# A change to a kernel

A Trainium2 kernel in raw Bass. Each change is traced through the code before it is run; then its result is given, and at the end why.

## The inputs

From the reference program:

~~~python
D_MODEL = 1024
BATCH = 1
SEQ = 512
DEPTH = 1
CHUNK = 64
ROPE_THETA = 10000.0
RMS_EPS = 1e-6
NEG_INF = -1e30
A_HEADS = 8
A_HEAD_DIM = 64
A_WIDTH = A_HEADS * A_HEAD_DIM
IDX_HEADS = 8
IDX_DIM = 64
IDX_ROPE_DIM = 32
TOPK_MAX = 256
SPARSE_Q_BLOCK = 32
B_HEADS = 8
B_NOPE_DIM = 64
B_ROPE_DIM = 32
B_QK_DIM = B_NOPE_DIM + B_ROPE_DIM
B_V_DIM = 64
B_WIDTH = B_HEADS * B_V_DIM
Q_LORA = 384
KV_LORA = 256
DENSE_Q_BLOCK = 128
D_MIX = A_WIDTH + B_WIDTH
IN_SPLITS = (A_WIDTH, A_WIDTH, A_WIDTH, A_WIDTH, IDX_HEADS * IDX_DIM, IDX_DIM, IDX_HEADS,
             Q_LORA, KV_LORA, B_ROPE_DIM, B_WIDTH)
D_IN = 4 * A_WIDTH + IDX_HEADS * IDX_DIM + IDX_DIM + IDX_HEADS + Q_LORA + KV_LORA + B_ROPE_DIM + B_WIDTH
DEPTH_2 = 4
N_MIXERS = 3
BLOCK = 128
N_BUCKETS = 32
MAX_DISTANCE = 128
N_BIAS_CH = 16
DA_HEADS = 8
DA_QK_DIM = 64
DA_V_DIM = 2 * DA_QK_DIM
SB_HEADS = 16
SB_DIM = D_MODEL // SB_HEADS
SW_Q_HEADS = 16
SW_KV_HEADS = 4
SW_DIM = 64
SW_WINDOW = 128
D_FF = 2752
def setup_inputs(seed=0):
    out = dict(first_inputs(seed))
    for name, value in second_inputs(seed + 1).items():
        if name != "x":
            out[name + "_2"] = value
    return out
def setup_inputs(seed=0):
    import zlib
    import numpy as np
    out = dict(_drawn_inputs(seed))
    spreads = {}
    factors = {'norm_gain': 3.956,
     'a_q_norm': 8.0,
     'a_k_norm': 8.0,
     'b_q_latent_norm': 8.0,
     'b_kv_latent_norm': 8.0,
     'b_q_norm': 8.0,
     'b_k_norm': 8.0,
     'sw_sinks_2': 64.0,
     'rel_bias_2': 2.798,
     'attn_norm_2': 8.0,
     'ffn_norm_2': 8.0,
     'da_lambda_2': 8.0,
     'da_subln_2': 8.0,
     'sw_w_qkv_2': 5.435,
     'ffn_conv_b_2': 8.0}
    for name, (base, spread) in spreads.items():
        noise = np.random.default_rng([zlib.crc32(name.encode()), seed]).standard_normal(out[name].shape)
        drawn = base * np.exp(spread * noise) if base else spread * noise
        out[name] = __import__('jax').numpy.asarray(drawn.astype(out[name].dtype))
    for name, factor in factors.items():
        out[name] = (out[name] * factor).astype(out[name].dtype)
    return out
~~~

## The kernel

This version passes the check below. Parts that the changes do not touch are left out, as marked.

~~~python
from contextlib import ExitStack
from itertools import chain as joined
import math
import numpy as np
import concourse.bass as bass
from concourse import mybir
F32 = mybir.dt.float32
F32R = mybir.dt.float32r
ALU = mybir.AluOpType
ACT = mybir.ActivationFunctionType
AX = mybir.AxisListType
P = 128
S = 512
D = 1024
KT = D // P
TT = S // P
# ... lines 17 to 26 left out
N_LAYERS = 4
# ... lines 28 to 30 left out
DOWN_K = (8, 8, 6)
# ... lines 32 to 37 left out
RESULT = (slice(0, 4), slice(4, 6), slice(6, 8))
TOEP = 640
BLOCK_OFF = (0, 128, 384, 768)
PACKED = 1280
BAND_OFF = (0, 128, 384, 640)
CAUSAL_W = [P * (i + 1) for i in range(TT)]
TURN_BASE = (0, 512, 1024, 896)
CAUSAL_TURN = [[(BLOCK_OFF[i] + P * k, TURN_BASE[k] + P * (i - k)) for k in range(i + 1)] for i in range(TT)]
BAND = [(P * max(i - 1, 0), P * min(i + 1, 2)) for i in range(TT)]
# ... lines 47 to 49 left out
MIXER = ("diff", "stick", "window", "diff")
C_NORM0 = 0
C_ATTN = C_NORM0 + KT
C_FFN = C_ATTN + N_LAYERS * KT
C_FINAL = C_FFN + N_LAYERS * KT
# ... lines 55 to 58 left out
N_COLS = C_CONV + N_LAYERS * F_TILES * 8
# ... lines 60 to 68 left out
class Stage:
    def __init__(self, base, totals):
        self.base, self.totals = base, totals
    def at(self, name, k):
        return self.base.get(name, 0) + k
    def after(self, **signals):
        return Stage({**self.base, **{k: self.base.get(k, 0) + v for k, v in signals.items()}}, self.totals)
    def slot(self, name, k, n):
        return (self.base.get(name, 0) + k) % n
# ... lines 78 to 85 left out
def pair_units():
# ... lines 87 to 91 left out
    return {u: n for n, u in enumerate(order)}
# ... lines 93 to 96 left out
GATE_UNITS = {u: n for n, u in enumerate(GATES)}
# ... lines 98 to 101 left out
def some_after(table, unit, first=0):
    done = first + sum(table[:unit])
    return range(done, done + table[unit])
ROOTS = {"q_latent": (0, 0, TT), "q_b": (1, 0, 32), "kv_latent": (2, 32, TT), "k_b": (3, 32, 32),
         "k_a": (4, 0, 32), "q_a": (5, 32, 32)}
TILES = KT
# ... lines 108 to 114 stand in the diff
WINDOW_Q_UNIT = [2, 3] + [t + 4 for t in range(2, TILES)]
WINDOW_V_UNIT = 5
HI_AT = {"diff": {3: (0, 1), 4: (1, 0), 5: (1, 2), 6: (2, 1), 7: (3, 0), 8: (3, 2), 9: (4, 1), 10: (5, 0),
                  11: (5, 2), 12: (6, 1), 13: (7, 0), 14: (8, 0)}}
HI_AT["stick"] = {**HI_AT["diff"], 14: (8, 1)}
HI_AT["window"] = {4: (0, 1), 5: (1, 2), 6: (4, 0), 7: (6, 0), 8: (7, 2)}
def plan_stages():
    def residual(parts):
        return {"piece": 4 * parts, "unit_ready": 8, "unit_taken": 8, "part_used": 4 * (parts - 1),
                "sq_ready": KT, "sq_added": KT - 1, "xh_ready": KT, "xl_ready": KT}
    def last_residual(parts):
        return {"piece": 4 * parts, "unit_ready": 9, "unit_taken": 9, "part_used": 3 * (parts - 1),
                "sq_ready": KT + 1, "sq_added": KT, "gained": KT + 1}
    def linear(pieces, units, **extra):
        return {"piece": pieces, "unit_ready": units, "unit_taken": units, **extra}
    def mix(mixer):
        n = len(PIECES_OF[mixer])
        t = {"piece": n, "pu_ready": 2 * n, "pu_taken": 2 * n, "su_ready": 8 * TILES, "su_taken": 8 * TILES,
             "r_turned": 1, "rtok_ready": 1, "pv_done": TILES, "oh_ready": TILES, "ol_ready": TILES}
# ... lines 134 to 139 stand in the diff
            t.update(absed=16, expabs=16, lned=16, above_ready=16, scanned=64, arg_ready=16)
        else:
            t.update(exped=64, sunk=16, lsum=16, rl_ready=16, normed=64)
# ... lines 143 to 145 left out
    plan = [("first", {"xh_ready": KT, "xl_ready": KT, "sq_ready": KT, "sq_added": KT - 1}),
# ... lines 147 to 154 left out
            ("attn", {"piece": 1, "unit_ready": len(UNITS), "unit_taken": len(UNITS), "gate_ready": 8,
                      "exped": 8 * PAIRS, "rl_ready": 2 * PAIRS,
                      "normed": TT * PAIRS, "normed_1": TT * PAIRS, "turned": 2 * PAIRS, "at_ready": 2 * PAIRS,
                      "pv_done": PAIRS, "o_taken": PAIRS, "oh_ready": PAIRS, "ol_ready": PAIRS}),
            ("w_out", residual(1))]
    for l in range(N_LAYERS):
        plan.append((f"norm_a{l}", norm))
        plan.append((f"mix{l}", mix(MIXER[l])))
        plan += [(f"w_o{l}", residual(1)),
# ... lines 164 to 167 left out
                 (f"down{l}", (last_residual if l == N_LAYERS - 1 else residual)(len(DOWN_K)))]
    plan += [("norm_last", {name: 2 * n for name, n in norm.items()}),
             ("final", {"out_ready": 2 * len(RESULT)})]
    stages, at = {}, {}
    for name, totals in plan:
        stages[name] = Stage(dict(at), totals)
        for k, v in totals.items():
            at[k] = at.get(k, 0) + v
    return stages, piece_ends(stages)
def piece_ends(stages):
    ends = []
    for name, b in stages.items():
        for j in range(b.totals.get("piece", 0)):
            if name.startswith("mix"):
# ... lines 182 to 204 left out
def vector_pieces(stages):
    return [b.at("piece", 3) for name, b in stages.items() if name.startswith("w_o")]
def project_bank(m, unit):
    return m.turn[:, 512 * (unit - 2):512 * (unit - 1)] if unit in (2, 3) else m.ring[unit % 2][:]
def index_banks(m):
    return [m.turn[:, 0:512], m.turn[:, 512:1024], m.turn[:, 1024:1536], m.out[:]]
class Memory:
    def __init__(self, nc, ctx):
# ... lines 213 to 269 left out
        self.ct_h = [self.at(f"ct_h{k}", [P, S], at[0], F32R) for k, at in enumerate(ct_at)]
        self.ct_l = [self.at(f"ct_l{k}", [P, S], at[1], F32R) for k, at in enumerate(ct_at)]
        self.csq = [self.at(f"csq{k}", [P, S], at[2]) for k, at in enumerate(ct_at)]
# ... lines 273 to 297 left out
        self.relu = [[self.at(f"relu{j}{i}", [P, CAUSAL_W[i]], relu_at[j][i - 1]) for i in range(1, TT)]
                     for j in range(2)]
        self.mask = self.at("mask", [P, PACKED], o + 24576)
        assert self.place["xl"] == xh_at + 16384
        self.e_1 = [[self.at(f"e_1{i}{j}", [P, PACKED], xh_at + 10240 * i + 5120 * j) for j in range(2)]
                    for i in range(2)]
        self.at_1 = [self.at(f"at_1{j}", [P, PACKED], xh_at + 20480 + 5120 * j) for j in range(2)]
# ... lines 305 to 307 left out
            self.at(f"o1l{4 + f}", [P, S], o + 49152 + 3072 * f, F32R) for f in range(4)]
        o = base
        self.oh = self.at("oh", [P, KT, S], o, F32R)
        self.ol = self.at("ol", [P, KT, S], o + 16384, F32R)
# ... lines 312 to 320 stand in the diff
        self.z = [self.at(f"z{i}", [P, PACKED], o + 49152 + 5120 * i) for i in range(4)]
        self.sp = [self.at(f"sp{i}", [P, PACKED], o + 69632 + 5120 * i) for i in range(2)]
        self.aT_s = [self.at(f"aT_s{i}", [P, PACKED], o + 79872 + 5120 * i) for i in range(2)]
        self.above = self.at("above", [P, PACKED], o + 90112)
# ... lines 325 to 338 left out
        self.ring = [psum(f"ring{i}", 512) for i in range(4)]
        self.turn = psum("turn", 1536)
# ... lines 341 to 348 left out
    def at(self, name, shape, offset, dt=F32):
        self.place[name] = offset
        return self.nc.alloc_sbuf_tensor_at(name, shape, dt, offset=offset)
# ... lines 352 to 358 left out
def three_passes(pe, out, w_hi, w_lo, x_hi, x_lo, first, last, weights_stationary=True):
# ... lines 360 to 362 left out
    for n, (stationary, moving) in enumerate(passes):
        ins = pe.matmul(out, stationary, moving, start=first and n == 0, stop=last and n == 2)
    return ins
def tensor_program(pe, m, st, plan):
    by_vector = vector_pieces(st)
    def wait_piece(b, k):
        p = b.at("piece", k)
        if p in by_vector:
            pe.wait_ge(m["own_lo"], by_vector.index(p) + 1)
        else:
            pe.wait_ge(m["lo_done"], p - sum(v < p for v in by_vector))
# ... lines 374 to 376 left out
    def feature_group(slot, half, k, x, out):
        w = slice(k * 256 + half * P, k * 256 + (half + 1) * P)
        return three_passes(pe, out, m.whi[slot][:, w], m.wlo[slot][:, w], *x, k == 0, k == KT - 1)
    def first_piece(b, nb, signal):
        wait_piece(b, 0)
        slot = b.slot("piece", 0, SLOTS)
        out = [m.ring[b.slot("unit_ready", half, 4)][:] for half in range(2)]
        for half in range(2):
# ... lines 385 to 391 left out
        for half in range(2):
# ... lines 393 to 399 left out
        for half in range(2):
# ... lines 401 to 413 left out
        for half in range(2):
# ... lines 415 to 425 left out
        for lo, n in ((0, 512), (512, TOEP - 512)):
# ... lines 427 to 478 left out
    def expand_unit(b, n, j, t, lo, cols, width, tiles, sums=iter(()), first=True, last=True):
# ... lines 480 to 516 left out
    def index_pair(k):
        f, i = k // (TT - 1), 1 + k % (TT - 1)
        pe.wait_ge(m["ix_taken"], f + 2)
        for j in range(2):
            part = slice(64 * j, 64 * j + 64)
            pe.matmul(index_bank(INDEX_TURNS + 2 * k + j)[:, 0:CAUSAL_W[i]], m.qip[f][part, i * P:(i + 1) * P],
                      m.kip[part, 0:CAUSAL_W[i]], start=True, stop=True).then_inc(m["ix_ready"], 1)
# ... lines 524 to 573 left out
        for n, unit in enumerate(GATES):
# ... lines 575 to 581 left out
    def attn(b, ob):
# ... lines 583 to 601 left out
        def turn(p, j):
            pe.wait_ge(m["at_ready"], b.at("at_ready", 2 * p + j))
            pe.wait_ge(m[("normed", "normed_1")[j]], b.at(("normed", "normed_1")[j], TT * (p + 1)))
            turn_blocks(m.e_1[p % 2][j], [x for i in range(TT) for x in CAUSAL_TURN[i]]).then_inc(m["turned"], 1)
        def pv(p):
            pe.wait_ge(m["at_ready"], b.at("at_ready", 2 * p + 2))
# ... lines 608 to 615 left out
            ins.then_inc(m["pv_done"], 1)
# ... lines 617 to 657 left out
    def residual(b, xs_of, parts, first=0, groups=4):
        split = "ol_ready" if len(parts) == 1 else "hl_ready"
        tiles = sum(parts)
        for g in range(first, groups):
            for c, nk in enumerate(parts):
# ... lines 663 to 665 left out
                for half in range(2):
# ... lines 667 to 669 left out
                    for k in range(nk):
                        w = slice(k * 256 + half * P, k * 256 + (half + 1) * P)
                        kk = sum(parts[:c]) + k
                        if g == 0 and half == 0:
                            pe.wait_ge(m[split], b.at(split, kk + 1 - tiles))
# ... lines 675 to 684 left out
    def last_features(b, nb):
        def part(unit, c, half, tok):
# ... lines 687 to 690 left out
            for k in range(DOWN_K[c]):
                w = slice(k * 256 + half * P, k * 256 + (half + 1) * P)
                kk = sum(DOWN_K[:c]) + k
# ... lines 694 to 701 left out
        for c in range(len(DOWN_K)):
            wait_piece(b, 3 * len(DOWN_K) + c)
            for _ in part(6, c, 0, slice(0, S)):
# ... lines 705 to 707 left out
        for c in range(len(DOWN_K)):
            for k, _ in enumerate(part(8, c, 1, TOKENS[1])):
# ... lines 710 to 718 left out
    def project(b, mixer, nb):
        yield from first_piece(b, nb, "pu_ready")
        for p, kind in list(enumerate(PIECES_OF[mixer]))[1:]:
# ... lines 722 to 724 left out
            slot = b.slot("piece", p, SLOTS)
            for half in range(2):
                unit = 2 * p + half
                if unit >= 4:
                    pe.wait_ge(m["pu_taken"], b.at("pu_taken", unit - 1 if unit >= 6 else unit - 3))
# ... lines 730 to 744 left out
    def early_out(b, mb, ol):
        def quantum(u, k):
            pe.wait_ge(m["ol_ready"], b.at("ol_ready", k + 1 - KT))
            slot = b.slot("piece", u // 2, SLOTS)
            return feature_group(slot, u % 2, k, (m.oh[:, k, :], ol[:, k, :]), m.ring[u][:])
        for u in range(4):
            if u % 2 == 0:
                wait_piece(b, u // 2)
            if u < 2:
                pe.wait_ge(m["pu_taken"], mb.at("pu_taken", mb.totals["pu_taken"] - 1 + u))
            else:
                pe.wait_ge(m["su_taken"], mb.at("su_taken", mb.totals["su_taken"] - 3 + u))
# ... lines 757 to 765 left out
    def score_pair(b, t, i, qs, ks, lo, n):
        for j in range(2):
            u = 8 * t + 2 * i + j
            if u < 2:
                pe.wait_ge(m["unit_taken"], b.at("unit_taken", 0))
            else:
                pe.wait_ge(m["su_taken"], b.at("su_taken", u - 1))
# ... lines 773 to 778 stand in the diff
        return ins
    class Work:
        def __init__(self, *parts):
            self.quanta, self.done = joined(*parts), 0
# ... lines 783 to 791 left out
    def mix_diff(b, nb, ob):
        work, starts = Work(project(b, "diff", nb), early_out(ob, b, m.ol)), STARTS["diff"]
        def turn(h):
            pe.wait_ge(m["at_ready"], b.at("at_ready", h))
            if h == 0:
                pe.wait_ge(m["pu_taken"], b.at("pu_taken", 4))
# ... lines 798 to 801 left out
        def pv(h):
            pe.wait_ge(m["at_ready"], b.at("at_ready", h + 1))
            pe.wait_ge(m["ov_ready"], b.at("ov_ready", h))
            pe.wait_ge(m["pu_taken"], b.at("pu_taken", V_UNIT[h // 2] + 1))
# ... lines 806 to 821 stand in the diff
                work.fill(2)
            if t >= 1:
                pv(t - 1)
            work.fill(4 if last else 6)
# ... lines 826 to 828 left out
            turn(t)
# ... lines 830 to 834 left out
    def mix_stick(b, nb, ob):
        work, starts = Work(project(b, "stick", nb), early_out(ob, b, m.ol)), STARTS["stick"]
        def turn(h):
            pe.wait_ge(m["arg_ready"], b.at("arg_ready", h + 1))
            pe.wait_ge(m["at_ready"], b.at("at_ready", h))
            if h == 0:
                pe.wait_ge(m["pu_taken"], b.at("pu_taken", 4))
            turn_blocks(m.z[h % 4], [x for i in range(TT) for x in CAUSAL_TURN[i]]).then_inc(m["turned"], 1)
        def pv(h):
            pe.wait_ge(m["at_ready"], b.at("at_ready", 2 * h + 2))
            pe.wait_ge(m["ol_ready"], b.at("ol_ready", h))
            pe.wait_ge(m["pu_taken"], b.at("pu_taken", V_UNIT[h // 2] + 1))
            for kk in range(TT):
                at = TURN_BASE[kk]
                for j in range(2):
                    c = 128 * (h % 2) + 64 * j
                    ins = pe.matmul(m.out[64 * j:64 * j + 64, kk * P:S], m.v[h // 2 % 2][:, kk, c:c + 64],
                                    m.aT_s[j][:, at:at + S - kk * P], start=kk == 0, stop=kk == TT - 1)
            ins.then_inc(m["pv_done"], 1)
        for t in range(TILES + 1):
            if t < TILES:
                work.fill_to(starts[t])
                if t >= SUMS_AHEAD:
                    turn(2 * t - 2)
                pe.wait_ge(m["pu_taken"], b.at("pu_taken", K_UNIT[t] + 1))
                for i in range(TT):
                    score_pair(b, t, i, m.qt[t % 2], m.kt[t % 2], 0, CAUSAL_W[i])
                    work.fill(1)
                work.fill(12 if t >= SUMS_AHEAD else 10)
            if t >= 1:
                if t < SUMS_AHEAD or t == TILES:
                    turn(2 * t - 2)
                    work.fill(6 if t < TILES else 3)
                turn(2 * t - 1)
# ... lines 869 to 871 left out
    def mix_window(b, nb, ob):
        work, starts = Work(project(b, "window", nb), early_out(ob, b, m.ol)), STARTS["window"]
        def turn(h):
            pe.wait_ge(m["at_ready"], b.at("at_ready", h))
            pe.wait_ge(m["normed"], b.at("normed", TT * (h + 1)))
            if h == 0:
                pe.wait_ge(m["pu_taken"], b.at("pu_taken", 4))
            turn_blocks(m.e_w[h % 4], [x for i in range(TT) for x in BAND_TURN[i]]).then_inc(m["turned"], 1)
        def pv(h):
            pe.wait_ge(m["at_ready"], b.at("at_ready", 2 * h + 2))
            pe.wait_ge(m["ol_ready"], b.at("ol_ready", h))
            pe.wait_ge(m["pu_taken"], b.at("pu_taken", WINDOW_V_UNIT + 1))
            for i in range(TT):
                for kk in range(max(i - 1, 0), i + 1):
                    at, c = kk * 256 + (i - kk) * P, 64 * (h // 2)
                    for j in range(2):
                        ins = pe.matmul(m.out[64 * j:64 * j + 64, i * P:(i + 1) * P], m.v_w[:, kk, c:c + 64],
                                        m.at_w[j][:, at:at + P], start=kk == max(i - 1, 0), stop=kk == i)
            ins.then_inc(m["pv_done"], 1)
        for t in range(TILES + 2):
            if t < TILES:
                work.fill_to(starts[t])
                pe.wait_ge(m["pu_taken"], b.at("pu_taken", WINDOW_Q_UNIT[t] + 1))
                for i in range(TT):
                    lo, n = BAND[i]
# ... lines 897 to 902 left out
            if 1 <= t < TILES + 1:
                if t == 1:
                    work.fill(3)
                turn(2 * t - 2)
                work.fill(2)
                turn(2 * t - 1)
                work.fill(2 if t < TILES else 3)
        work.finish()
    def up(b, nb):
# ... lines 912 to 916 left out
        slot, unit = b.slot("piece", LAST, SLOTS), 2 * LAST
        wait_unit_free(b, unit + 1)
        for k in range(KT):
            w = slice(k * P, (k + 1) * P)
# ... lines 921 to 923 left out
    for name in plan:
        b = st[name]
# ... lines 926 to 939 left out
        elif name == "attn":
            attn(b, st["w_out"])
        elif name == "w_out":
            residual(b, lambda k: (m.o1h[(k + 4) % KT][:], m.o1l[(k + 4) % KT][:]), (KT,), 2)
        elif name.startswith("mix"):
            run = {"diff": mix_diff, "stick": mix_stick, "window": mix_window}[MIXER[int(name[-1])]]
            run(b, st[f"norm_a{name[-1]}"], st[f"w_o{name[-1]}"])
        elif name.startswith("w_o"):
            residual(b, lambda k: (m.oh[:, k, :], m.ol[:, k, :]), (KT,), 2)
        elif name.startswith("up"):
            up(b, st[f"norm_f{name[-1]}"])
        elif name.startswith("down"):
            last = name == LAST_DOWN
            residual(b, lambda k: (m.hh[:, k, :], m.hl[:, k, :]), DOWN_K, groups=3 if last else 4)
            if last:
                last_features(b, st["norm_last"])
def pool_program(pool, m, st, n_pieces):
    b = st["attn"]
    by_vector = vector_pieces(st)
    def normalise(p):
        pool.wait_ge(m["rl_ready"], b.at("rl_ready", 2 * p + 2))
        for i in range(TT):
            row = m.e_1[p % 2][1][:, BLOCK_OFF[i]:BLOCK_OFF[i] + CAUSAL_W[i]]
            pool.tensor_scalar(row, row, m.rl[:, p % 2, 1, i:i + 1], None, ALU.mult).then_inc(m["normed_1"], 1)
    def norm_queries(k, half):
        x = (rearranged(m.q_b, "p h t c -> p (h t) c"), rearranged(m.q_a, "p t f (h c) -> p (t f h) c", c=A_DIM))[k]
        part = x[:, 16 * half:16 * half + 16]
# ... lines 967 to 972 stand in the diff
        if p == b.at("piece", 3):
            for pair in range(PAIRS):
                normalise(pair)
        if p in by_vector:
# ... lines 977 to 979 left out
        for q in range(4):
            part = slice(512 * q, 512 * q + 512)
            ins = pool.tensor_tensor(m.wlo[slot][:, part], m.raw[slot][:, part], m.whi[slot][:, part].bitcast(F32),
                                     ALU.subtract)
# ... lines 984 to 989 stand in the diff
        sp.dma_start(m.h[:, 2 * q:2 * q + 2, :], d["x"][:, 2 * q:2 * q + 2, :]).then_inc(m[f"x_landed{q}"], 16)
        sp.dma_start(m.raw[0][:, 512 * q:512 * q + 512],
                     d["pieces"][0][:, 512 * q:512 * q + 512]).then_inc(m[f"first_landed{q}"], 16)
# ... lines 993 to 1013 left out
def scalar_program(act, m, d, st, plan, n_pieces, out):
    def split_hi(b, j):
        p = b.at("piece", j)
# ... lines 1017 to 1019 left out
        act.activation(m.whi[p % SLOTS][:], m.raw[p % SLOTS][:], ACT.Copy).then_inc(m["hi_done"], 1)
    def split_x(b, k, gain):
        act.activation(m.xh[:, k, :], m.h[:, k, :], ACT.Copy,
# ... lines 1023 to 1028 left out
    def first(b):
        act.preload_act_table_set("natural_log_exp_and_others")
        act.wait_ge(m["gain_landed"], 16)
        for k in range(KT):
            if k % 2 == 0:
                q = k // 2
                part = slice(512 * q, 512 * q + 512)
                act.wait_ge(m[f"first_landed{q}"], 16)
                act.activation(m.whi[0][:, part], m.raw[0][:, part], ACT.Copy).then_inc(m["first_hi"], 1)
# ... lines 1038 to 1050 left out
        n, at, groups = ROOTS[name]
# ... lines 1052 to 1065 left out
    def latent_tile(b, u, k):
        gain = m.cols[:, C_LATENT + k:C_LATENT + k + 1]
        act.wait_ge(m["unit_ready"], b.at("unit_ready", u + 1))
        unit = m.ring[b.slot("unit_ready", u, 4)]
        act.activation(m.ct_h[k][:], unit[:], ACT.Copy, scale=gain).then_inc(m["ct_hi"], 1)
# ... lines 1071 to 1098 left out
        for u, unit in enumerate((2, 3, 6, 7)):
# ... lines 1100 to 1112 left out
    def expand_q(b):
# ... lines 1114 to 1116 left out
        for n in range(UQ_UNITS):
            j, t = divmod(n, TT)
            act.wait_ge(m["unit_ready"], b.at("unit_ready", n + 1))
            act.activation(m.q_b[:, 4 * j:4 * j + 4, t, :],
                           m.ring[b.slot("unit_ready", n, 4)][:, 0:384].rearrange("p (h c) -> p h c", c=B_QK),
                           ACT.Copy, scale=m.latent_scale[:, 1, t:t + 1]).then_inc(m["unit_taken"], 1)
# ... lines 1123 to 1128 left out
    def expand_kv(b):
# ... lines 1130 to 1132 left out
        for n in range(KV_UNITS):
# ... lines 1134 to 1138 left out
            act.activation(m.v_b[:, t, 256 * half:256 * half + 256].rearrange("p (h c) -> p h c", c=64),
                           unit[:, :, B_NOPE:128], ACT.Copy, scale=scale).then_inc(m["unit_taken"], 1)
# ... lines 1141 to 1193 left out
    def attn(b):
        def exps(p):
            for j, i in pair_scores(p):
                act.wait_ge(m["unit_taken"], b.at("unit_taken", UNITS[("score", p, j, i)] + 1))
                row = m.e_1[p % 2][j][:, BLOCK_OFF[i]:BLOCK_OFF[i] + CAUSAL_W[i]]
                act.activation(row, row, ACT.Exp, bias=m.nmax[:, p % 2, j, i:i + 1], scale=-1.0,
                               accum_out=m.lsum[:, p % 2, j, i:i + 1]).then_inc(m["exped"], 1)
        def take_turned(p, j):
            act.wait_ge(m["turned"], b.at("turned", 2 * p + j + 1))
            if p >= 1:
                act.wait_ge(m["pv_done"], b.at("pv_done", p))
            act.activation(m.at_1[j][:], m.turn[:, 0:PACKED], ACT.Copy).then_inc(m["at_ready"], 1)
        def out_high(p):
            act.wait_ge(m["o_taken"], b.at("o_taken", p + 1))
            act.activation(m.o1h[(p + 4) % 8][:], m.ot[p % 2][:], ACT.Copy).then_inc(m["oh_ready"], 1)
# ... lines 1209 to 1232 left out
    def tile_exps(b, t, i, e, widths, offs):
        for j in range(2):
            act.wait_ge(m["su_taken"], b.at("su_taken", 8 * t + 2 * i + j + 1))
# ... lines 1236 to 1254 stand in the diff
                act.activation(m.oh[:, h, :], m.od[h % 3][:], ACT.Copy, scale=scale).then_inc(m["oh_ready"], 1)
            if t < TILES:
                for i in range(TT):
                    tile_exps(b, t, i, lambda j: m.e[t % 2][j], CAUSAL_W, BLOCK_OFF)
                if t + 2 < TILES:
                    load_bias(t + 2)
            hi_at(b, "diff", t, 1)
            if 1 <= t < TILES + 1:
                h = t - 1
                act.wait_ge(m["o_taken"], b.at("o_taken", h + 1))
                if h >= 2:
# ... lines 1266 to 1277 stand in the diff
    def mix_stick(b):
        act.dma_start(m.strict[:], d["strict"]).then_inc(m["strict_landed"], 16)
        split_hi(b, 2)
        def softplus(h):
            t, j = divmod(h, 2)
            sp = m.sp[j][:]
            act.wait_ge(m["su_taken"], b.at("su_taken", 8 * t + 7 + j))
# ... lines 1285 to 1291 left out
        def above_zero(h):
            act.wait_ge(m["su_taken"], b.at("su_taken", 8 * (h // 2) + 7 + h % 2))
            act.wait_ge(m["scanned"], b.at("scanned", TT * h))
            act.activation(m.above[:], m.z[h % 4][:], ACT.Relu).then_inc(m["above_ready"], 1)
        def weights(h):
            act.wait_ge(m["turned"], b.at("turned", h + 1))
            if h >= 2:
                act.wait_ge(m["pv_done"], b.at("pv_done", h // 2))
            act.activation(m.aT_s[h % 2][:], m.turn[:, 0:PACKED], ACT.Exp).then_inc(m["at_ready"], 1)
        for t in range(TILES + 1):
            hi_at(b, "stick", t, 0)
# ... lines 1303 to 1311 left out
            hi_at(b, "stick", t, 1)
# ... lines 1313 to 1320 left out
            hi_at(b, "stick", t, 2)
    def mix_window(b):
# ... lines 1323 to 1328 left out
        def weights(h):
            act.wait_ge(m["turned"], b.at("turned", h + 1))
            if h >= 2:
                act.wait_ge(m["pv_done"], b.at("pv_done", h // 2))
            act.activation(m.at_w[h % 2][:], m.turn[:, 0:896], ACT.Copy).then_inc(m["at_ready"], 1)
# ... lines 1334 to 1368 left out
        for half, tok in enumerate(TOKENS):
# ... lines 1370 to 1419 left out
def vector_program(dve, m, st, plan):
# ... lines 1421 to 1428 left out
    by_vector = vector_pieces(st)
# ... lines 1430 to 1432 left out
    def split_lo(b, k, gain):
        dve.wait_ge(m["xh_ready"], b.at("xh_ready", k + 1))
        dve.scalar_tensor_tensor(m.xl[:, k, :], m.h[:, k, :], m.cols[:, gain + k:gain + k + 1],
                                 m.xh[:, k, :].bitcast(F32), ALU.mult, ALU.subtract).then_inc(m["xl_ready"], 1)
# ... lines 1437 to 1447 left out
    def first(b):
        dve.memset(m.ones[:], 1.0).then_inc(m["set_up"], 1)
        for k in range(KT):
            if k % 2 == 0:
                part = slice(256 * k, 256 * k + 512)
                dve.wait_ge(m["first_hi"], k // 2 + 1)
                dve.tensor_tensor(m.wlo[0][:, part], m.raw[0][:, part], m.whi[0][:, part].bitcast(F32),
                                  ALU.subtract).then_inc(m["first_lo"], 1)
# ... lines 1456 to 1462 left out
    def bias_diagonals():
        dve.wait_ge(m["diag_made"], 1)
        dve.tensor_scalar(m.diag[:, 0:S], m.turn[0:N_CH, 0:S], -1.0, None, ALU.mult).then_inc(m["diag_ready"], 1)
# ... lines 1466 to 1501 left out
        n, at, groups = ROOTS[name]
# ... lines 1503 to 1509 left out
        n, at, groups = ROOTS[name]
# ... lines 1511 to 1526 left out
        for table, at in zip(tables, gains):
# ... lines 1528 to 1532 left out
    def latent_low(b, u, k):
        dve.wait_ge(m["ct_hi"], {4: 2, 2: 4, 3: 6, 0: 8, 1: 10}[k])
        dve.scalar_tensor_tensor(m.ct_l[k][:], ring(b, u)[:], m.cols[:, C_LATENT + k:C_LATENT + k + 1],
                                 m.ct_h[k][:].bitcast(F32), ALU.mult, ALU.subtract).then_inc(m["unit_taken"], 1)
# ... lines 1537 to 1539 left out
        dve.tensor_copy(m.misc_f[0:MISC, :], m.ring[1][0:MISC, :]).then_inc(m["unit_taken"], 1)
# ... lines 1541 to 1575 left out
        at = ROOTS[name][1]
# ... lines 1577 to 1656 left out
        dve.tensor_tensor(m.gate[:, (u + 4) % 8, :], ring(b, unit)[:], m.r[:], ALU.mult).then_inc(m["unit_taken"], 1)
    def gates(b):
        dve.wait_ge(m["unit_taken"], b.at("unit_taken", 0))
        for n, unit in enumerate(GATES):
# ... lines 1661 to 1676 left out
    def pick_round(t):
# ... lines 1678 to 1682 left out
        for i in range(1, TT):
            own.done(dve.match_replace(m.mask[:, BLOCK_OFF[i]:BLOCK_OFF[i] + CAUSAL_W[i]], m.w8[:, i - 1, :],
                                       left[i - 1], PICKED))
    def make_mask():
        own.settle()
        own.done(dve.tensor_copy(m.mask[:, 0:P], m.chunk[:, 3 * P:S]))
        own.done(dve.tensor_scalar(m.mask[:, P:PACKED], m.mask[:, P:PACKED], PICKED / 2, BIG, ALU.is_gt, ALU.mult))
        own.settle()
    def attn(b):
        def scores(p):
            for j, i in pair_scores(p):
                if p >= 2:
                    dve.wait_ge(m["turned"], b.at("turned", 2 * p - 2 if p >= PAIRS_B else 2 * (p - 2) + j + 1))
                k, n = UNITS[("score", p, j, i)], CAUSAL_W[i]
                bias = m.chunk[:, 3 * P - P * i:S] if p < PAIRS_B else m.mask[:, BLOCK_OFF[i]:BLOCK_OFF[i] + n]
                wait_unit(b, k)
                dve.tensor_tensor_reduce(m.e_1[p % 2][j][:, BLOCK_OFF[i]:BLOCK_OFF[i] + n], ring(b, k)[:, 0:n],
                                         bias, 1.0, 3e38, ALU.add, ALU.min,
                                         m.nmax[:, p % 2, j, i:i + 1]).then_inc(m["unit_taken"], 1)
        def take_reciprocal(p, j):
            last = max(n for n, u in enumerate(pair_scores(p)) if u[0] == j)
            dve.wait_ge(m["exped"], b.at("exped", 8 * p + last + 1))
            dve.reciprocal(m.rl[:, p % 2, j, :], m.lsum[:, p % 2, j, :]).then_inc(m["rl_ready"], 1)
        def normalise(p):
            dve.wait_ge(m["rl_ready"], b.at("rl_ready", 2 * p + 1))
            for i in range(TT):
                row = m.e_1[p % 2][0][:, BLOCK_OFF[i]:BLOCK_OFF[i] + CAUSAL_W[i]]
# ... lines 1710 to 1713 left out
        def gate(p):
            dve.wait_ge(m["pv_done"], b.at("pv_done", p + 1))
            dve.tensor_tensor(m.ot[p % 2][:], m.out[:], m.gate[:, (p + 4) % 8, :], ALU.mult).then_inc(m["o_taken"], 1)
        def low(p):
            f = (p + 4) % 8
            dve.wait_ge(m["oh_ready"], b.at("oh_ready", p + 1))
            dve.tensor_tensor(m.o1l[f][:], m.ot[p % 2][:], m.o1h[f][:].bitcast(F32),
                              ALU.subtract).then_inc(m["ol_ready"], 1)
# ... lines 1722 to 1747 left out
    def take_v(b, unit, v, half):
        dve.wait_ge(m["pu_ready"], b.at("pu_ready", unit + 1))
        dve.tensor_tensor(v[:, 2 * half:2 * half + 2, :], project_bank(m, unit).rearrange("p (t c) -> p t c", t=2),
                          rtok_spread(half, 256), ALU.mult).then_inc(m["pu_taken"], 1)
    def take_feature(b, unit, dst, factor):
# ... lines 1753 to 1759 stand in the diff
        if n == 4 and g == 0:
            take_rtok(b)
# ... lines 1762 to 1767 stand in the diff
    def mix_diff(b, layer):
        slot = MIXER[:layer].count("diff")
# ... lines 1770 to 1777 stand in the diff
                if t >= 2:
                    dve.wait_ge(m["turned"], b.at("turned", t - 1))
                for i in range(TT):
                    for j in range(2):
                        u, n = 8 * t + 2 * i + j, CAUSAL_W[i]
                        dve.wait_ge(m["su_ready"], b.at("su_ready", u + 1))
                        dve.tensor_tensor_reduce(block(t, j, i), m.ring[2 + j][:, 0:n],
# ... lines 1785 to 1792 stand in the diff
                if h >= 3:
                    dve.wait_ge(m["ol_ready"], b.at("ol_ready", h - 2))
                dve.tensor_copy(m.od[h % 3][:], m.out[:]).then_inc(m["o_taken"], 1)
            if 2 <= t:
                h = t - 2
                dve.wait_ge(m["oh_ready"], b.at("oh_ready", h + 1))
                dve.scalar_tensor_tensor(m.ol[:, h, :], m.od[h % 3][:], scale, m.oh[:, h, :].bitcast(F32), ALU.mult,
                                         ALU.subtract).then_inc(m["ol_ready"], 1)
            if t < TILES:
                dve.wait_ge(m["exped"], b.at("exped", 8 * t + 8))
                dve.reciprocal(m.rl[:, t % 2, :, :], m.lsum[:, t % 2, :, :]).then_inc(m["rl_ready"], 1)
                dve.wait_ge(m["rl_ready"], b.at("rl_ready", t + 1))
                dve.tensor_scalar(m.c1[:], m.rl[:, t % 2, 1, :], m.neg_lam[:, slot:slot + 1], None,
                                  ALU.mult).then_inc(m["c1_ready"], 1)
                dve.wait_ge(m["c1_ready"], b.at("c1_ready", t + 1))
# ... lines 1808 to 1814 stand in the diff
                                             block(t, 1, i), ALU.mult, ALU.add).then_inc(m["normed"], 1)
            if 1 <= t < TILES + 1:
                h = t - 1
                dve.wait_ge(m["osum_done"], b.at("osum_done", h + 1))
                if h >= 2:
                    dve.wait_ge(m["on_ready"], b.at("on_ready", h - 1))
                dve.tensor_scalar(m.ov[h % 2][:], m.out[:], 1.0 / P, EPS, ALU.mult,
                                  ALU.add).then_inc(m["ov_ready"], 1)
                dve.wait_ge(m["ors_ready"], b.at("ors_ready", h + 1))
# ... lines 1824 to 1830 stand in the diff
    def mix_stick(b):
        take_qk_v(b, 0, 0.125)
        take_qk_v(b, 1, 0.125)
        dve.wait_ge(m["strict_landed"], 16)
        def sums(h):
# ... lines 1836 to 1838 left out
            for i in range(TT):
                at = slice(BLOCK_OFF[i], BLOCK_OFF[i] + CAUSAL_W[i])
# ... lines 1841 to 1843 left out
            dve.tensor_tensor(z[:], z[:], sp[:], ALU.subtract).then_inc(m["arg_ready"], 1)
        for t in range(TILES + 2):
            if SUMS_AHEAD <= t < TILES + 1:
                sums(2 * t - 2)
            if t < TILES:
                if t >= 2:
                    dve.wait_ge(m["turned"], b.at("turned", 2 * t - 2))
                for i in range(TT):
                    for j in range(2):
                        u, n = 8 * t + 2 * i + j, CAUSAL_W[i]
                        dve.wait_ge(m["su_ready"], b.at("su_ready", u + 1))
                        dve.tensor_tensor(m.z[(2 * t + j) % 4][:, BLOCK_OFF[i]:BLOCK_OFF[i] + n], m.ring[2 + j][:, 0:n],
                                          m.strict[:, S - n:S], ALU.add).then_inc(m["su_taken"], 1)
                if t == TILES - 1:
                    take_qk_v(b, 3 * t + 1, 0.125)
                take_qk_v(b, 3 * t + 2, 0.125)
# ... lines 1860 to 1867 left out
            if t < TILES:
                take_qk_v(b, 3 * t + 3, 0.125)
            if t < TILES - 2:
                take_qk_v(b, 3 * t + 4, 0.125)
    def mix_window(b):
        def take(unit):
# ... lines 1874 to 1879 left out
            elif unit >= 2:
                take_feature(b, unit, m.qt[unit % 2], -0.125)
            else:
                dve.wait_ge(m["pu_ready"], b.at("pu_ready", unit + 1))
                for g in range(2):
                    src = slice(64 * g, 64 * g + 64)
# ... lines 1886 to 1891 left out
                ins.then_inc(m["pu_taken"], 1)
# ... lines 1893 to 1905 left out
        for unit in range(3):
            take(unit)
        dve.wait_ge(m["wbias_landed"], 64)
        for t in range(TILES + 2):
            if t < TILES:
                if t >= 2:
                    dve.wait_ge(m["turned"], b.at("turned", 2 * t - 2))
                for i in range(TT):
                    for j in range(2):
                        u, (lo, n) = 8 * t + 2 * i + j, BAND[i]
                        dve.wait_ge(m["su_ready"], b.at("su_ready", u + 1))
                        dve.tensor_tensor_reduce(m.e_w[2 * (t % 2) + j][:, BAND_OFF[i]:BAND_OFF[i] + n],
                                                 m.ring[2 + j][:, 0:n], m.wbias[:, 2 * t + j, 256 - n:256], 1.0,
                                                 m.neg_sinks[:, 2 * t + j:2 * t + j + 1], ALU.add, ALU.min,
                                                 m.nmax[:, t % 2, j, i:i + 1]).then_inc(m["su_taken"], 1)
# ... lines 1921 to 1934 left out
    def piece_low(p):
        slot = p % SLOTS
        dve.wait_ge(m["hi_done"], p)
        dve.tensor_tensor(m.wlo[slot][:], m.raw[slot][:], m.whi[slot][:].bitcast(F32),
                          ALU.subtract).then_inc(m["own_lo"], 1)
# ... lines 1940 to 1943 left out
            dve.tensor_tensor(m.h[:, k, :], ring(b, k)[:], m.h[:, k, :], ALU.add).then_inc(m["unit_taken"], 1)
# ... lines 1945 to 1948 left out
        for half, tok in enumerate(TOKENS):
# ... lines 1950 to 1975 left out
                dve.tensor_tensor(m.h[:, k, :], ring(b, k)[:], m.h[:, k, :], ALU.add).then_inc(m["unit_taken"], 1)
# ... lines 1977 to 1984 left out
        signal, before = (("tap1", "tap2"), ("tap0", "tap1"))[shift - 1]
# ... lines 1986 to 1988 left out
    def up(b, layer):
        for t in range(UP_PIECES):
# ... lines 1991 to 1999 left out
                dve.tensor_tensor(m.u[g][:], ring(b, 2 * t + g)[:], m.r[:], ALU.mult).then_inc(m["unit_taken"], 1)
# ... lines 2001 to 2012 left out
            dve.tensor_tensor(m.hl[:, t, :], y[:], m.hh[:, t, :].bitcast(F32), ALU.subtract).then_inc(m["hl_ready"], 1)
    def last_up(b, taps):
        n, low, high = 2 * LAST, slice(0, HALF), slice(HALF, P)
        dve.wait_ge(m["unit_ready"], b.at("unit_ready", n + 2))
        dve.tensor_tensor(m.u[0][:], ring(b, n)[:], m.r[:], ALU.mult).then_inc(m["unit_taken"], 2)
# ... lines 2018 to 2029 left out
        dve.tensor_tensor(m.hh[high, LAST, :], y, m.hh[low, LAST, :].bitcast(F32),
                          ALU.subtract).then_inc(m["hl_ready"], 1)
# ... lines 2032 to 2101 left out
def piece(w):
    k, n = w.shape
    kt = -(-k // P)
# ... lines 2105 to 2182 left out
    half = dims // 2
# ... lines 2184 to 2198 left out
    before = (i[None] < i[:, None]).astype(np.float32)
# ... lines 2200 to 2220 left out
~~~

## The check

Each version is built for the chip and then run in the instruction-level simulator with its race detector on. The run must end, and the outputs must be finite and agree with the reference within bounds. A version can fail by a data race, a semaphore race, a deadlock, NaN or inf, wrong values, a read of memory that it has not written, or a refusal by the build. The simulator fills memory that was never written with NaN and refuses most reads of bytes that still belong to an earlier tile.

## Change 1, to the kernel above

~~~diff
--- before.py
+++ after.py
@@ -108,7 +108,7 @@
 QK_V = ("qk", "qk", "v") * 4
 PIECES_OF = {"diff": QK_V, "stick": QK_V, "window": ("k", "q", "v", "q", "q", "q")}
 SUMS_AHEAD = 2
-STARTS = {"diff": (24, 47, 70, 92, 115, 139, 163, 184), "stick": (24, 46, 68, 91, 115, 139, 163, 181),
+STARTS = {"diff": (30, 50, 72, 95, 120, 142, 167, 187), "stick": (24, 46, 68, 91, 115, 139, 163, 181),
           "window": (30, 44, 60, 68, 76, 84, 92, 100)}
 K_UNIT = [6 * (t // 2) + 2 * (t % 2) + 1 for t in range(TILES)]
 V_UNIT = [6 * g + 5 for g in range(TILES // 2)]
@@ -134,6 +134,7 @@
         heads = TILES if mixer == "diff" else 2 * TILES
         t.update({"turned": heads, "at_ready": heads})
         if mixer == "diff":
+            t.update(q_high=16, q_low=16, k_high=16, k_low=16, q_doubled=8 * 32)
             t.update(exped=64, rl_ready=8, c1_ready=8, e1_scaled=32, normed=32, o_taken=8, osq_ready=8, osum_done=8,
                      ov_ready=8, oln_ready=8, ors_ready=8, on_ready=8)
         elif mixer == "stick":
@@ -312,9 +313,11 @@
         self.qt = [self.at(f"qt{i}", [P, S], o + 32768 + 2048 * i) for i in range(2)]
         self.kt = [self.at(f"kt{i}", [P, S], o + 36864 + 2048 * i) for i in range(2)]
         self.v = [self.at(f"v{i}", [P, TT, 256], o + 40960 + 4096 * i) for i in range(2)]
-        self.e = [[self.at(f"e{i}{j}", [P, PACKED], o + 49152 + 10240 * i + 5120 * j) for j in range(2)]
-                  for i in range(2)]
-        self.aT = [self.at(f"aT{i}", [P, PACKED], o + 69632 + 5120 * i) for i in range(2)]
+        e_1 = self.at("e1", [P, PACKED], o + 59392)
+        self.e = [[self.at(f"e{i}0", [P, PACKED], o + 49152 + 5120 * i), e_1] for i in range(2)]
+        self.aT = self.at("aT", [P, PACKED], o + 64512)
+        self.q2 = self.at("q2", [P, 2, 2, S], o + 69632, F32R)
+        self.k2 = [self.at(f"k2{j}", [P, S], o + 14336 + 16384 * j, F32R) for j in range(2)]
         self.toep = [self.at(f"toep{i}", [P, 2, S], o + 79872 + 4096 * i) for i in range(2)]
         self.ov = [self.at(f"ov{i}", [P, S], o + 88064 + 2048 * i) for i in range(2)]
         self.od = [self.at(f"od{i}", [P, S], o + 92160 + 2048 * i) for i in range(3)]
@@ -773,6 +776,16 @@
             part = slice(64 * j, 64 * j + 64)
             pe.matmul(m.ring[2 + j][:, 0:n], qs[part, i * P:(i + 1) * P], ks[part, lo:lo + n],
                       start=True, stop=True).then_inc(m["su_ready"], 1)
+    def stacked_pair(b, t, i, lo, n):
+        for j in range(2):
+            u = 8 * t + 2 * i + j
+            if u < 2:
+                pe.wait_ge(m["unit_taken"], b.at("unit_taken", 0))
+            else:
+                pe.wait_ge(m["su_taken"], b.at("su_taken", u - 1))
+            out, keys = m.ring[2 + j][:, 0:n], m.k2[j][:, lo:lo + n]
+            pe.matmul(out, m.q2[:, j, 0, i * P:(i + 1) * P], keys, start=True, stop=False)
+            pe.matmul(out, m.q2[:, j, 1, i * P:(i + 1) * P], keys, start=False, stop=True).then_inc(m["su_ready"], 1)
     def turn_blocks(src, places):
         for at, to in places:
             ins = pe.transpose(m.turn[:, to:to + P], src[:, at:at + P], m.ident[:])
@@ -806,16 +819,17 @@
             for kk in range(TT):
                 at = TURN_BASE[kk]
                 ins = pe.matmul(m.out[:, kk * P:S], m.v[h // 2 % 2][:, kk, P * (h % 2):P * (h % 2) + P],
-                                m.aT[h % 2][:, at:at + S - kk * P], start=kk == 0, stop=kk == TT - 1)
+                                m.aT[:, at:at + S - kk * P], start=kk == 0, stop=kk == TT - 1)
             ins.then_inc(m["pv_done"], 1)
         def squares(h):
             pe.wait_ge(m["osq_ready"], b.at("osq_ready", h + 1))
             pe.matmul(m.out[:], m.ones[:], m.sq[:, h % 2, :], start=True, stop=True).then_inc(m["osum_done"], 1)
         for t in range(TILES):
             work.fill_to(starts[t])
-            pe.wait_ge(m["pu_taken"], b.at("pu_taken", K_UNIT[t] + 1))
+            pe.wait_ge(m["q_doubled"], b.at("q_doubled", 32 * t + 32))
+            pe.wait_ge(m["k_low"], b.at("k_low", 2 * t + 2))
             for i in range(TT):
-                score_pair(b, t, i, m.qt[t % 2], m.kt[t % 2], 0, CAUSAL_W[i])
+                stacked_pair(b, t, i, 0, CAUSAL_W[i])
                 work.fill(2)
             last = t == TILES - 1
             if last:
@@ -967,6 +981,18 @@
         pool.wait_ge(m["q_rotated"], k + 1)
         pool.tensor_tensor(part, part, m.q_norm[:, k, 16 * half:16 * half + 16].unsqueeze(2).broadcast_to(
             [P, 16, part.shape[2]]), ALU.mult).then_inc(m["q_normed"], 1)
+    def queries_low(b, t):
+        pool.wait_ge(m["q_high"], b.at("q_high", 2 * t + 2))
+        for j in range(2):
+            half = slice(64 * j, 64 * j + 64)
+            if j:
+                pool.wait_ge(m["q_low"], b.at("q_low", 2 * t + 1))
+            pool.tensor_tensor(m.q2[half, j, 1, :], m.qt[t % 2][half, :], m.q2[half, j, 0, :].bitcast(F32),
+                               ALU.subtract).then_inc(m["q_low"], 1)
+    queries = {}
+    for l in range(N_LAYERS):
+        mb, at = st[f"mix{l}"], {"diff": (1, 3, 5, 6, 8, 9, 11, 12)}.get(MIXER[l], ())
+        queries.update({mb.at("piece", j): (mb, t) for t, j in enumerate(at)})
     between = {st["heads"].at("piece", 1): [(0, 0)], st["heads"].at("piece", 2): [(0, 1)],
                b.at("piece", 0): [(1, 0), (1, 1)]}
     for p in range(1, n_pieces):
@@ -984,6 +1010,11 @@
         ins.then_inc(m["lo_done"], 1)
         for k, half in between.get(p, ()):
             norm_queries(k, half)
+        if p in queries:
+            mb, t = queries[p]
+            pool.wait_ge(m["lo_done"], p - sum(v < p for v in by_vector))
+            queries_low(mb, t)
+            pool.wait_ge(m["q_low"], mb.at("q_low", 2 * t + 2))
 def sync_program(sp, m, d, ends, finish):
     sp.dma_start(m.cols[:, 0:KT], d["cols"][:, 0:KT]).then_inc(m["gain_landed"], 16)
     for q in range(4):
@@ -1236,19 +1267,38 @@
             row = e(j)[:, offs[i]:offs[i] + widths[i]]
             act.activation(row, row, ACT.Exp, bias=m.nmax[:, t % 2, j, i:i + 1], scale=-1.0,
                            accum_out=m.lsum[:, t % 2, j, i:i + 1]).then_inc(m["exped"], 1)
+    def queries_high(b, t):
+        act.wait_ge(m["pu_taken"], b.at("pu_taken", K_UNIT[t]))
+        for j in range(2):
+            half = slice(64 * j, 64 * j + 64)
+            act.activation(m.q2[half, j, 0, :], m.qt[t % 2][half, :], ACT.Copy).then_inc(m["q_high"], 1)
+    def keys_high(b, t):
+        act.wait_ge(m["pu_taken"], b.at("pu_taken", K_UNIT[t] + 1))
+        for j in range(2):
+            half = slice(64 * j, 64 * j + 64)
+            act.activation(m.k2[j][half, :], m.kt[t % 2][half, :], ACT.Copy).then_inc(m["k_high"], 1)
+    def double_queries(b, t):
+        act.wait_ge(m["q_low"], b.at("q_low", 2 * t + 2))
+        for j in range(2):
+            half, other = slice(64 * j, 64 * j + 64), slice(64 - 64 * j, 128 - 64 * j)
+            act.dma_start(m.q2[other, j, :, :].bitcast(F32),
+                          m.q2[half, j, :, :].bitcast(F32)).then_inc(m["q_doubled"], 16)
     def mix_diff(b, layer):
         scale = 1.0 - lambda_init(layer)
         act.wait_ge(m["bias_stored"], 32)
         load_bias(0)
         load_bias(1)
+        queries_high(b, 0)
+        keys_high(b, 0)
         split_hi(b, 2)
+        double_queries(b, 0)
         for t in range(TILES + 2):
             hi_at(b, "diff", t, 0)
             if 1 <= t < TILES + 1:
                 act.wait_ge(m["turned"], b.at("turned", t))
-                if t >= 3:
-                    act.wait_ge(m["pv_done"], b.at("pv_done", t - 2))
-                act.activation(m.aT[(t - 1) % 2][:], m.turn[:, 0:PACKED], ACT.Copy).then_inc(m["at_ready"], 1)
+                if t >= 2:
+                    act.wait_ge(m["pv_done"], b.at("pv_done", t - 1))
+                act.activation(m.aT[:], m.turn[:, 0:PACKED], ACT.Copy).then_inc(m["at_ready"], 1)
             if 2 <= t:
                 h = t - 2
                 act.wait_ge(m["on_ready"], b.at("on_ready", h + 1))
@@ -1266,12 +1316,17 @@
                     act.wait_ge(m["osum_done"], b.at("osum_done", h - 1))
                 act.activation(m.sq[:, h % 2, :], m.od[h % 3][:], ACT.Square).then_inc(m["osq_ready"], 1)
             hi_at(b, "diff", t, 2)
+            if t + 1 < TILES:
+                queries_high(b, t + 1)
             if 1 <= t < TILES + 1:
                 h = t - 1
                 act.wait_ge(m["ov_ready"], b.at("ov_ready", h + 1))
                 act.activation(m.ov[h % 2][:], m.ov[h % 2][:], ACT.Ln).then_inc(m["oln_ready"], 1)
                 act.wait_ge(m["oln_ready"], b.at("oln_ready", h + 1))
                 act.activation(m.ov[h % 2][:], m.ov[h % 2][:], ACT.Exp, scale=-0.5).then_inc(m["ors_ready"], 1)
+            if t + 1 < TILES:
+                keys_high(b, t + 1)
+                double_queries(b, t + 1)
     def take_out(b, t):
         act.wait_ge(m["pv_done"], b.at("pv_done", t + 1))
         act.activation(m.oh[:, t, :], m.out[:], ACT.Copy).then_inc(m["oh_ready"], 1)
@@ -1753,7 +1808,13 @@
         dve.wait_ge(m["pu_ready"], b.at("pu_ready", unit + 1))
         dve.scalar_tensor_tensor(dst[:], project_bank(m, unit), factor, m.r[:], ALU.mult,
                                  ALU.mult).then_inc(m["pu_taken"], 1)
-    def take_qk_v(b, unit, factor):
+    def keys_low(b, t):
+        dve.wait_ge(m["k_high"], b.at("k_high", 2 * t + 2))
+        for j in range(2):
+            half, other = slice(64 * j, 64 * j + 64), slice(64 - 64 * j, 128 - 64 * j)
+            dve.tensor_tensor(m.k2[j][other, :], m.kt[t % 2][half, :], m.k2[j][half, :].bitcast(F32),
+                              ALU.subtract).then_inc(m["k_low"], 1)
+    def take_qk_v(b, unit, factor, stacked=False):
         g, n = divmod(unit, 6)
         if unit >= TILES * 3:
             return
@@ -1762,6 +1823,8 @@
         if n >= 4:
             take_v(b, unit, m.v[g % 2], n - 4)
         elif n % 2 == 0:
+            if stacked and g >= 1:
+                dve.wait_ge(m["q_low"], b.at("q_low", 4 * g + n - 2))
             take_feature(b, unit, m.qt[n // 2], factor)
         else:
             take_feature(b, unit, m.kt[n // 2], 1.0)
@@ -1770,8 +1833,9 @@
         scale = 1.0 - lambda_init(layer)
         def block(t, j, i):
             return m.e[t % 2][j][:, BLOCK_OFF[i]:BLOCK_OFF[i] + CAUSAL_W[i]]
-        take_qk_v(b, 0, -0.125)
-        take_qk_v(b, 1, -0.125)
+        take_qk_v(b, 0, -0.125, True)
+        take_qk_v(b, 1, -0.125, True)
+        keys_low(b, 0)
         for t in range(TILES + 2):
             if t < TILES:
                 dve.wait_ge(m[f"toep{t % 2}"], 16 * (4 * slot + t // 2 + 1))
@@ -1785,8 +1849,8 @@
                                                  m.toep[t % 2][:, j, 3 * P - P * i:S], 1.0, 3e38, ALU.add, ALU.min,
                                                  m.nmax[:, t % 2, j, i:i + 1]).then_inc(m["su_taken"], 1)
                 if t == TILES - 1:
-                    take_qk_v(b, 3 * t + 1, -0.125)
-                take_qk_v(b, 3 * t + 2, -0.125)
+                    take_qk_v(b, 3 * t + 1, -0.125, True)
+                take_qk_v(b, 3 * t + 2, -0.125, True)
             if 1 <= t < TILES + 1:
                 h = t - 1
                 dve.wait_ge(m["pv_done"], b.at("pv_done", h + 1))
@@ -1808,7 +1872,7 @@
                 for i in range(TT):
                     dve.tensor_scalar(block(t, 1, i), block(t, 1, i), m.c1[:, i:i + 1], None,
                                       ALU.mult).then_inc(m["e1_scaled"], 1)
-                take_qk_v(b, 3 * t + 3, -0.125)
+                take_qk_v(b, 3 * t + 3, -0.125, True)
                 for i in range(TT):
                     dve.wait_ge(m["e1_scaled"], b.at("e1_scaled", TT * t + i + 1))
                     dve.scalar_tensor_tensor(block(t, 0, i), block(t, 0, i), m.rl[:, t % 2, 0, i:i + 1],
@@ -1824,7 +1888,9 @@
                 dve.scalar_tensor_tensor(m.od[h % 3][:], m.od[h % 3][:], m.cols[:, C_SUBLN + slot:C_SUBLN + slot + 1],
                                          m.ov[h % 2][:], ALU.mult, ALU.mult).then_inc(m["on_ready"], 1)
             if t < TILES - 2:
-                take_qk_v(b, 3 * t + 4, -0.125)
+                take_qk_v(b, 3 * t + 4, -0.125, True)
+            if t + 1 < TILES:
+                keys_low(b, t + 1)
     def take_low(b, t):
         dve.wait_ge(m["oh_ready"], b.at("oh_ready", t + 1))
         dve.tensor_tensor(m.ol[:, t, :], m.out[:], m.oh[:, t, :].bitcast(F32), ALU.subtract).then_inc(m["ol_ready"], 1)
~~~

### Trace

**1. The diff, in order.**
- STARTS["diff"] rises.
- The stage totals gain q_high, q_low, k_high, k_low (16 each) and q_doubled (256).
- `e[0][1]` and `e[1][1]` become one buffer at o+59392. aT becomes one buffer at o+64512. q2 goes at o+69632, and k2[0]/k2[1] at o+14336 and o+30720.
- TensorE: `stacked_pair` replaces `score_pair` in diff, and the score waits become q_doubled and k_low.
- GpSimd: `queries_low` after chosen pieces.
- ScalarE: `queries_high`, `keys_high`, `double_queries`, and the single aT wait.
- VectorE: `keys_low`, and a q_low wait before each q unit from g=1.

**2. Bytes.** A PACKED fp32 row is 5120 bytes. e00 is 49152..54272, e10 ..59392, e1 ..64512, aT ..69632. q2 is 2·2·512·4 = 8192, so 69632..77824, below toep at 79872. k2[0] is 14336..16384, exactly `oh[:,7,:]`. k2[1] is 30720..32768, exactly `ol[:,7,:]`, and qt begins at 32768. The only live overlap is with oh/ol tile 7.

**3. Is tile 7 written while k2 is still read?** ScalarE writes `oh[:,7,:]` at t=9. It passed `tile_exps` for t=7, which waits for every su_taken of that tile, and each su_taken follows a su_ready attached to the second matmul. VectorE writes `ol[:,7,:]` at t=9, after its own su_ready waits. `early_out` reads tile 7 behind ol_ready. At the front, `keys_high(b, 0)` waits for pu_taken, so TensorE has left the previous stage's reads. This is ordered.

**4. Single k2 and q2: can tile t+1 overwrite tile t?** `queries_high(b, t + 1)` and `keys_high(b, t + 1)` stand on ScalarE after `tile_exps` of t, hence after all 8 scores. GpSimd's slot 1 follows q_high, the DMA follows q_low, and VectorE's other half follows k_high. The DMA reads the half that q_high rewrites next. Scores t waited for `32 * t + 32`, the full count of both DMAs, so that read has ended. The partial counts of two DMAs sharing one semaphore, which the Trainium skill's DMA page warns about, do no harm, because only the sum of both is awaited.

**5. qt and kt reuse.** Tile T's q unit is 6g+n with T = 2g+n/2, and it must follow the low split of T−2, that is q_low 2(T−2)+2 = 4g+n−2. This is the constant in the code. For T=2 it gives 2, and for T=7 (g=3, n=2) it gives 12. kt for T=2 is unit 7, taken at the end of t=1. `keys_low(b, 0)` precedes it on VectorE and waited for k_high 2, so ScalarE's read is done too. The next layer's rewrite of qt comes after scores 7, which depend on q_low through q_doubled.

**6. Arithmetic.** For j, the own half of q2 holds q high in slot 0 and q low in slot 1, and the DMA repeats both in the other half. k2[j] holds k high in its own half and k low in the other. The two matmuls sum qh·kh + qh·kl and ql·kh + ql·kl, and the start/stop flags make one group in ring[2+j]. All 128 partitions are written before the wait opens. The factor −0.125 is unchanged.

**7. Operands.** GpSimd touches only SBUF. Both inputs of `keys_low` start on the same partition, so the two-quadrant hang does not arise. Only its output moves to the other half, as in `hh[high, LAST, :]` built from `hh[low, ...]`. The ScalarE-issued DMA keeps one dtype on both sides through bitcast, which HWDGE requires.

**8. e1 and aT.** VectorE writes block(t+1,1,i) behind su_ready of scores t+1, which TensorE issues after `turn(t)` and that turn's waits for the `normed` of t. ScalarE's exps on e1 lie between su_taken and exped. aT for head t−1 waits for `pv_done` t−1, that is pv(t−2). TensorE issues pv(t−2) in iteration t−1, ahead of `turn(t)` of that trip. There is no cycle.

**9. GpSimd order.** Pieces 1,3,5,6,8,9,11,12 carry tiles 0..7. Their hi splits are at (0,1),(1,2),(2,1),(3,2),(4,1),(5,2),(6,1) for tiles 1..7, each before `queries_high` of the same tile at the end of that trip. At piece 3, GpSimd waits for q_high 4, which needs unit 2, taken on VectorE after scores 0. Piece 4 is split only at (1,0), so nothing earlier is starved. The `lo_done` value matches `wait_piece`.

**10. Does VectorE have the units before `keys_low(b, t + 1)`?** It first takes 3t+4: units 4,7,10,13,16,19 for t=0..5, and unit 21 at t=6. TensorE must have issued them by start t+1. If a unit is 8 quanta and the first piece F, unit u ends at F+8(u−1): with F=16 these are 40,64,88,112,136,160,176 against 50,72,95,120,142,167,187. All are met, and the raised STARTS fit the new need.

**11. Can TensorE run too far before the last score pair?** From unit 6 on, unit u waits for unit u−2 to be taken. Three fills of 2 precede pair i=3. At t=1 unit 7 needs unit 5, which is taken after scores 1: 50+6=56 against F+40. At t=2..6, 78,101,126,148,173 lie under F+64, 88, 112, 136, 160 for F=16. At t=7, `early_out` needs unit 22 taken after the scores, and 187+6=193 meets F+176. This blocks if F is 16 exactly and passes from F=17. `first_piece` and `Work` are left out, so F is not printed. The first piece also shares its place with the norm, so more than 16 is plausible, but not shown.

**12. Weighing.** No printed line leaves a buffer unordered or a count short. The riskiest new access is the rewrite of the single k2/q2 under running scores, closed by `tile_exps` waiting on su_taken before `queries_high(b, t + 1)`. The remaining danger is a deadlock at t=7 through the quantum count, which rests on unseen lines. The forecast is a pass, with deadlock as the runner-up.

Verdict before the run: it passes the check (chance of passing: 76 in 100).

### Result

The version deadlocked.

~~~text
DeadlockException: Deadlock detected!
simulate(): machine quiescent with 27 timeline(s) still parked — deadlock:
  core 0 I-12656: parked on SemWait { wait: SyncWait { sync_type: semaphore, id: 162, ant_name: Some("pu_taken"), wait_mode: sem_ge_imm, wait_value: Some(23), wait_reg: None }, receive_overhead_ns: 12 }
  core 0 I-2724: parked on SemWait { wait: SyncWait { sync_type: semaphore, id: 165, ant_name: Some("su_taken"), wait_mode: sem_ge_imm, wait_value: Some(63), wait_reg: None }, receive_overhead_ns: 8 }
  core 0 I-319: parked on SemWait { wait: SyncWait { sync_type: semaphore, id: 114, ant_name: Some("unit_ready"), wait_mode: sem_ge_imm, wait_value: Some(146), wait_reg: None }, receive_overhead_ns: 0 }
  core 0 I-5984: parked on SemWait { wait: SyncWait { sync_type: semaphore, id: 202, ant_name: Some("su_ready"), wait_mode: sem_ge_imm, wait_value: Some(63), wait_reg: None }, receive_overhead_ns: 7 }
[cut]
~~~

## Trying a fix

Step 11 names this fault. Of the printed part of the message, I-12656 waits for `pu_taken` 23, the first wait of `early_out`; I-2724 for `su_taken` 63 and I-5984 for `su_ready` 63, both u=62, pair i=3 of t=7. The last start, 187, sets it off: 187+6=193 exceeds likely 192 project quanta.

~~~diff
--- before.py
+++ after.py
@@ -109,5 +109,5 @@
 PIECES_OF = {"diff": QK_V, "stick": QK_V, "window": ("k", "q", "v", "q", "q", "q")}
 SUMS_AHEAD = 2
-STARTS = {"diff": (30, 50, 72, 95, 120, 142, 167, 187), "stick": (24, 46, 68, 91, 115, 139, 163, 181),
+STARTS = {"diff": (30, 50, 72, 95, 120, 142, 167, 184), "stick": (24, 46, 68, 91, 115, 139, 163, 181),
           "window": (30, 44, 60, 68, 76, 84, 92, 100)}
 K_UNIT = [6 * (t // 2) + 2 * (t % 2) + 1 for t in range(TILES)]
~~~

With 184, the three fills before pair i=3 end at 190, which the version before the change also reached, and at or below the 191 quanta this run appears to have passed. The keys of t=7 need unit 21, about quantum 176, so the start is still late enough. The layer 3 diff mixer uses the same tuple. The risk left is a race or wrong value in the later stages that the deadlock kept from running; the printed orderings of q2 and k2 hold. Chance of passing: 82 in 100.

The patched version passed the check.

The run confirms that lowering the last start ends the deadlock and that no second fault shows in the check; the patched version was not run on a chip. It is a cure: the fill before the last pair stays inside `project`. It gives up only the last raised start, 187 back to 184, and keeps the other seven. The try's 192 rested on the left-out yields of `first_piece` and `project`. The wait for `pu_taken` 23 is the first one of `early_out` on that semaphore; `wait_piece(b, u // 2)` stands before it. The tuple serves both diff layers, so no other place needs mending.

## Why change 1 failed

The rule comes from the code: an in-order stream must not wait for an increment that depends on its own later instructions. Before the change, 184+6 = 190 kept `early_out`'s first `pu_taken` wait behind the last scores. The Trainium skill's page on debugging hangs lists an unsatisfiable set of semaphore waits as a usual cause, so a chip would hang too.

The trace in hindsight. Step 11 reached the right place: "187+6=193 meets F+176. This blocks if F is 16 exactly and passes from F=17". It then dismissed it because the first piece "also shares its place with the norm, so more than 16 is plausible". Nothing printed supports extra quanta. `QK_V` gives 12 pieces of two units each, and `feature_group` starts a unit at `k == 0` and ends it at `k == KT - 1`, so a quantum for each k gives 24·8 = 192, and step 10 had already worked with F=16.

The yields of `first_piece` and `project` are left out, so the count could not be certain beforehand. The runs fix it, at eight quanta a unit: the patched version keeps 50, so t=1 needs 56 ≤ F+40, and the failure needs F+176 < 193. Together they give F=16.

Step 10's "the raised STARTS fit the new need" tested only the lower bound. Step 12 ranked the block below a pass. The orderings of q2, k2, qt and kt in steps 3, 4 and 5 hold.

To carry over. When a change moves the fill targets of an in-order stream that interleaves background work, count the quanta pulled before the last foreground instruction against the first background wait that depends on it; a margin of one quantum decides, so take the plain count (units times `KT`) unless a line adds to it.
